# A change to a kernel

A Trainium2 kernel in raw Bass. Each change is traced through the code before it is run; then its result is given, and at the end why.

## The inputs

From the reference program:

~~~python
D_MODEL = 1024
BATCH = 1
SEQ = 256
DEPTH = 2
GRID_W = 64
CTX_LEN = 256
N_MIXERS = 2
N_SUB = 3
D_FF = 2816
MACARON_W = 0.5
NORM_EPS = 1e-6
GDN_DK = 128
GDN_DV = 128
GDN_HEADS = D_MODEL // GDN_DV
GDN_CONV = 5
GDN_CHUNK = 64
GDN_IN = 4 * D_MODEL + 4 * GDN_HEADS
DIFF_HD = 64
DIFF_VD = 2 * DIFF_HD
DIFF_HEADS = D_MODEL // DIFF_VD
DIFF_IN = 3 * D_MODEL
Q_BLOCK = 128
ROPE_BASE = 10000.0
N_GDN = (DEPTH + 1) // 2
N_DIFF = DEPTH // 2
kernel_name = 'hybrid_gdn_diffattn_macaron_dit'
F32 = jnp.float32
_drawn_inputs = setup_inputs
def setup_inputs(seed: int = 0) -> dict:
    key = jax.random.key(seed)
    ks = jax.random.split(key, 24)
    nrm = jax.random.normal
    D = D_MODEL
    dt = jnp.exp(jax.random.uniform(ks[12], (N_GDN, 2, GDN_HEADS), F32, math.log(1e-3), math.log(1e-1)))
    return {
        'x': nrm(ks[0], (BATCH, SEQ, D), F32),
        'c': nrm(ks[1], (BATCH, D), F32),
        'ctx': nrm(ks[2], (BATCH, CTX_LEN, D), F32),
        'c_ctx': nrm(ks[3], (D,), F32),
        'w_mod': nrm(ks[4], (DEPTH, D, N_SUB * 3 * D), F32) * (0.5 * D ** -0.5),
        'b_mod': nrm(ks[5], (DEPTH, N_SUB * 3 * D), F32) * 0.02,
        'norm_pre': 1.0 + 0.02 * nrm(ks[6], (DEPTH, N_SUB, D), F32),
        'norm_post': 1.0 + 0.02 * nrm(ks[7], (DEPTH, N_SUB, D), F32),
        'ffn_w_in': nrm(ks[8], (DEPTH, 2, D, 2 * D_FF), F32) * D ** -0.5,
        'ffn_w_out': nrm(ks[9], (DEPTH, 2, D_FF, D), F32) * D_FF ** -0.5,
        'gdn_w_in': nrm(ks[10], (N_GDN, D, GDN_IN), F32) * D ** -0.5,
        'gdn_conv': nrm(ks[11], (N_GDN, GDN_CONV, 3 * D), F32) * GDN_CONV ** -0.5,
        'gdn_A_log': jnp.log(jax.random.uniform(ks[13], (N_GDN, 2, GDN_HEADS), F32, 1.0, 16.0)),
        'gdn_dt_bias': dt + jnp.log(-jnp.expm1(-dt)),
        'gdn_o_gain': 1.0 + 0.02 * nrm(ks[14], (N_GDN, GDN_DV), F32),
        'gdn_w_out': nrm(ks[15], (N_GDN, D, D), F32) * D ** -0.5,
        'diff_w_in': nrm(ks[16], (N_DIFF, D, DIFF_IN), F32) * D ** -0.5,
        'diff_lambda': nrm(ks[17], (N_DIFF, 4, DIFF_HD), F32) * 0.1,
        'diff_subln': 1.0 + 0.02 * nrm(ks[18], (N_DIFF, DIFF_VD), F32),
        'diff_w_out': nrm(ks[19], (N_DIFF, D, D), F32) * D ** -0.5,
    }
def setup_inputs(seed=0):
    import zlib
    import numpy as np
    out = dict(_drawn_inputs(seed))
    spreads = {}
    factors = {'norm_pre': 4.066,
     'norm_post': 5.508,
     'gdn_o_gain': 8.0,
     'diff_lambda': 5.719,
     'diff_subln': 8.0}
    for name, (base, spread) in spreads.items():
        noise = np.random.default_rng([zlib.crc32(name.encode()), seed]).standard_normal(out[name].shape)
        drawn = base * np.exp(spread * noise) if base else spread * noise
        out[name] = __import__('jax').numpy.asarray(drawn.astype(out[name].dtype))
    for name, factor in factors.items():
        out[name] = (out[name] * factor).astype(out[name].dtype)
    return out
~~~

## The kernel

This version passes the check below. Parts that the changes do not touch are left out, as marked.

~~~python
import math
from contextlib import ExitStack, contextmanager
import numpy as np
import concourse.bass as bass
from concourse import mybir
F32 = mybir.dt.float32
ALU = mybir.AluOpType
ACT = mybir.ActivationFunctionType
AX_X = mybir.AxisListType.X
ds = bass.ds
P = 128
D = 1024
KC = D // P
LAT = 256
CTX = 256
TOK = CTX + LAT
# ... lines 17 to 20 left out
HEADS = 8
# ... lines 22 to 24 left out
HALF = 64
NC = TOK // P
# ... lines 27 to 42 left out
def constant_blocks():
# ... lines 44 to 55 left out
    rot = np.zeros((P, P))
    for k in range(0, P, 2):
        rot[k + 1, k] = -1.0
        rot[k, k + 1] = 1.0
    blocks["rot"] = rot
    half = HALF // 2
    inv = (np.float32(10000.0) ** (-np.arange(0, half, 2, dtype=np.float32) / np.float32(half))).astype(np.float32)
    tok = np.arange(LAT)
    ang = np.concatenate([(tok // GRID_W).astype(np.float32)[:, None] * inv,
                          (tok % GRID_W).astype(np.float32)[:, None] * inv], axis=-1)
    feat = (i % HALF) // 2
    blocks["cos"] = np.cos(ang).T[feat]
# ... lines 68 to 75 left out
class Steps:
    def __init__(self, eng, sem):
        self.eng, self.sem, self.n, self.i, self.stride = eng, sem, 0, None, 0
    def did(self, ins):
        ins.then_inc(self.sem, 1)
        self.n += 1
        return self.n + self.i * self.stride if self.i is not None else self.n
    def link(self, ins):
        self.eng.wait_ge(self.sem, self.did(ins))
    @contextmanager
    def loop(self, count, stride):
        with self.eng.Fori(0, count) as i:
            before = self.n
            self.i, self.stride = i, stride
            yield i
            assert self.n - before == stride, (self.n - before, stride)
        self.i, self.n = None, before + count * stride
SEMAPHORES = """
# ... lines 94 to 96 left out
 acc_done acc_freed silu_done scales_ready
 out_squared post_sum post_root
 x_squared square_summed pre_root h_ready
 act_steps dve_steps
 conv_done
 ab_turned b_sigmoid a_abs a_exp g_ready G_summed G_exp head_closed
 qk_squared v_fixed pack_fixed qk_sums qk_roots qk_normed kv_turned grams decays_spread
 kv_copied exps_done tail_done qdec_done kdec_done diffs_done decays_done incl_done intra_done o_normed m2_done
 t_turned t_copied p1_done p1_masked ty_done ty_updated
# ... lines 106 to 112 stand in the diff
def hybrid_backbone(nc, x, c, ctx_in, c_ctx, w_mod, b_mod, norm_pre, norm_post, ffn_w_in, ffn_w_out,
                    gdn_w_in, gdn_conv, gdn_A_log, gdn_dt_bias, gdn_o_gain, gdn_w_out,
                    diff_w_in, diff_lambda, diff_subln, diff_w_out, consts, out):
    places, n_const = constant_places()
    unit0, group0, mod0 = [], [], {}
    u = g = 0
    m = MOD_FIRST
    for n, (kind, _, _) in enumerate(SUBS):
        unit0.append(u)
        group0.append(g)
        u += UNITS[kind]
        g += GROUPS[kind]
# ... lines 125 to 128 left out
    ffns = [n for n, s in enumerate(SUBS) if s[0] == "ffn"]
    with ExitStack() as ctx:
        def sb(name, shape):
            return ctx.enter_context(nc.sbuf_tensor(name, shape, F32))
        S = {name: ctx.enter_context(nc.semaphore(name)) for name in SEMAPHORES}
        w_landed = [ctx.enter_context(nc.semaphore(f"w_landed{i}")) for i in range(SLOTS)]
        m_landed = [ctx.enter_context(nc.semaphore(f"m_landed{i}")) for i in range(MSLOTS)]
        bank = ctx.enter_context(nc.psum_tensor("bank", [P, 8, 512], F32))
# ... lines 137 to 139 left out
        big = sb("big", [P, 4 * KC, TOK])
# ... lines 141 to 149 left out
        lamv = sb("lamv", [P, 8])
        pack_w = 5 * 2 * NC
        pack = sb("pack", [P, HEADS, pack_w])
        lam_row = sb("lam_row", [P, 4 * HALF])
        alog = sb("alog", [P, 2 * HEADS])
        dtb = sb("dtb", [P, 2 * HEADS])
        eps_col = sb("eps_col", [P, 4])
        ROOM = 7464
        room = sb("room", [P, ROOM])
# ... lines 159 to 168 left out
        def k_(name):
            at, n = places[name]
            return cst[:, at:at + n]
        ident, ones = k_("ident"), k_("ones")
        flat_big = big[:, :, :].rearrange("p a b -> p (a b)")
        flat_hs = hs[:, :, :].rearrange("p a b -> p (a b)")
        carve = Carver(room, ROOM)
# ... lines 176 to 178 left out
        carve = Carver(room, ROOM)
        convp = carve(2, 2 * (LAT + 2 * PAD))
# ... lines 181 to 183 left out
        gate_t = carve(7, NC * 2 * HEADS)
        carve = Carver(room, ROOM)
# ... lines 186 to 198 left out
        carve = Carver(flat_hs, KC * TOK)
        expg = carve(2, TOK)
        m2t = carve(2, TOK)
        yy = carve(2, TOK)
        p1m = carve(2, TOK)
        carve = Carver(mring[:, :, :].rearrange("p a b -> p (a b)"), MSLOTS * D)
        sqk = carve(2, TOK)
        tt_ = carve(2, TOK)
        gt = carve(2, TOK)
        intra_odd = carve(2, TOK)
        carve = Carver(room, ROOM)
# ... lines 210 to 229 stand in the diff
                for par in range(2):
                    body(it * 2 + par, par, True)
            body(HEADS - 2, 0, True)
            body(HEADS - 1, 1, False)
        def chunks(a):
            return a.rearrange("p (n e) -> p n e", n=NC)
        def per_token(f, d, par):
            return hpack[par][:, (f * 2 + d) * NC:(f * 2 + d + 1) * NC].unsqueeze(2).to_broadcast([P, NC, P])
        def col(f, d, t, par):
            return hpack[par][:, (f * 2 + d) * NC + t:(f * 2 + d) * NC + t + 1]
# ... lines 240 to 247 left out
        def lo(n):
            return CTX if n >= 4 else 0
        def pre_lo(n):
            return CTX if n > 4 else 0
        def seg(first):
            both = [(slice(0, CTX), 1), (slice(CTX, TOK), 0)]
# ... lines 254 to 258 left out
        def _(sp):
# ... lines 260 to 276 left out
            for dst, src in ((alog[:, :], gdn_A_log), (dtb[:, :], gdn_dt_bias)):
                sp.dma_start(dst, src.rearrange("o d h -> o (d h)").to_broadcast([P, 2 * HEADS])
# ... lines 279 to 315 left out
        def _(pool):
            def mod_loads(l):
                with pool.Fori(0, 9) as v:
                    for k in range(KC):
                        pool.wait_ge(S["mod_started"], l * 9 * KC + v * KC + k + 1)
                        pool.dma_start(mring[:, k % MSLOTS, :], w_mod[l, k * P:(k + 1) * P, ds(v * D, D)]
                                       ).then_inc(m_landed[k % MSLOTS], 16)
            mod_loads(0)
            def of(sem, n, per, k):
                pool.wait_ge(S[sem], n * per + k)
            def v_fix(n):
                nc.gpsimd.tensor_copy(vfix, big[:, ds(n + 2 * KC, 1), :]).then_inc(S["v_fixed"], 1)
            def incl_decays(n, par):
                for d in range(2):
                    of("decays_done", n, 2, d + 1)
                    nc.gpsimd.tensor_tensor(chunks(intra[par][:, d, :]), chunks(gt[:, d, :]),
                                            k_(f"incl{d}").unsqueeze(1).to_broadcast([P, NC, P]), ALU.mult
                                            ).then_inc(S["incl_done"], 1)
            def decayed_qk(n):
                of("t_turned", n, 2, 2)
                of("exps_done", n, 2, 2)
                for d in range(2):
                    nc.gpsimd.tensor_tensor(qdec[:, d, :], qk_n[:, 1, :], expg[:, d, :], ALU.mult).then_inc(S["qdec_done"], 1)
                for d in range(2):
                    nc.gpsimd.tensor_tensor(kdec[:, d, :], qk_n[:, 0, :], expg[:, d, :], ALU.mult).then_inc(S["kdec_done"], 1)
            def one_head(h, par, more):
                of("kv_copied", h, 2, 2)
                of("pack_fixed", h, 1, 1)
                for d in range(2):
                    nc.gpsimd.tensor_tensor(chunks(ktail[:, d, :]), chunks(ktok), per_token(4, d, par),
                                            ALU.mult).then_inc(S["tail_done"], 1)
                if more:
                    of("head_closed", h, 1, 1)
                    v_fix(h + 1)
                    incl_decays(h + 1, 1 - par)
                    decayed_qk(h + 1)
                of("o_root", h, 1, 1)
                nc.gpsimd.tensor_tensor(osum, osum, orin, ALU.mult).then_inc(S["o_normed"], 1)
                of("o_normed", h, 1, 1)
                nc.gpsimd.tensor_tensor(big[:, ds(h + 2 * KC, 1), :], osum.unsqueeze(1), big[:, ds(h + 3 * KC, 1), :], ALU.mult
                                        ).then_inc(S["head_closed"], 1)
            pool.wait_ge(S["head_closed"], 1)
            v_fix(0)
            incl_decays(0, 0)
            decayed_qk(0)
# ... lines 361 to 372 stand in the diff
            turn = nc.tensor.transpose
            pe.wait_ge(S["consts_landed"], 16)
            pe.wait_ge(S["rows_landed"], N_SMALL * 16)
            for b, rows in enumerate(ROWS.values()):
                turn(bank[:, b, 0:rows], rows_in[0:rows, b, :], ident[0:rows, 0:rows]).then_inc(S["rows_turned"], 1)
            pe.wait_ge(S["x_landed"], 32)
            for k in range(KC):
                b = (5 + k) % 8
# ... lines 381 to 385 left out
            def mod_unit(i, k):
# ... lines 387 to 389 left out
                for q in range(4):
                    last = mm(bank[32 * q:32 * q + 2, 4, 0:256], cond[:, k, :],
# ... lines 392 to 403 left out
            def group(g, r, w, rhs, cols=TOK, rows=P, starts=False, ready=None):
                pe.wait_ge(S["acc_freed"], g + 1)
                n_k = w.shape[1]
                for k in range(n_k):
                    if ready is not None:
                        ready(k)
                    last = mm(bank[0:rows, r % 4, 0:cols], w[:, k, :], rhs(k), start=(k == 0), stop=(k == n_k - 1))
# ... lines 411 to 415 left out
            with pe.Fori(0, MOD_FIRST // KC) as i:
# ... lines 417 to 419 left out
            for n, (kind, l, j) in enumerate(SUBS):
# ... lines 421 to 427 left out
                if kind == "ffn":
# ... lines 429 to 453 left out
                    def out_four(it, with_mod):
                        for r in range(4):
# ... lines 456 to 458 left out
                            unit_wait(uo + it * 4 + r, uo + r)
# ... lines 460 to 470 left out
                if kind == "gdn":
                    with pe.Fori(0, 4) as it:
                        for r in range(4):
                            unit_wait(u0 + it * 4 + r, u0 + r)
# ... lines 475 to 490 left out
                    mm(bank[:, 6, 0:64], ones, gate_t[:, 2, :], start=True, stop=True).then_inc(S["G_summed"], 1)
                    def of(sem, n, per, k):
                        pe.wait_ge(S[sem], n * per + k)
# ... lines 494 to 530 left out
                    def one_head(h, par, more):
# ... lines 532 to 559 left out
                        for st in range(NC):
# ... lines 561 to 575 left out
                            for d in range(2):
                                if st:
                                    of("o_added", h, 8, 2 * (st - 1) + d + 1)
                                    mm(bank[:, 2 + d, 0:P], state[:, d, :], qdec[:, d, tc[d]], start=True, stop=False)
                                of("v_scaled", h, 8, 2 * st + d + 1)
                                if st < NC - 1:
                                    mm(bank[:, d, 2 * P:3 * P], ktail[:, d, tc[d]], vnew[:, d, :], start=True, stop=True
                                       ).then_inc(S["s_done"], 1)
                                if st == 0:
                                    of("intra_done", h, 2, 2)
                                mm(bank[:, 2 + d, 0:P], vnew[:, d, :], intra[par][:, d, tc[d]], start=(st == 0), stop=True
                                   ).then_inc(S["o_done"], 1)
                        if more:
# ... lines 589 to 591 left out
                        mm(bank[:, 6, :], ones, orin, start=True, stop=True).then_inc(S["o_sum"], 1)
                    pe.wait_ge(S["head_closed"], 1)
# ... lines 594 to 598 left out
                    heads_of(lambda n: pe.Fori(0, n), one_head)
                    pe.wait_ge(S["head_closed"], HEADS + 1)
                    uo, go = u0 + 17, g0 + 33
                    for r in range(4):
                        unit_wait(uo + r, uo + r)
                        for jj in range(2):
                            q = 2 * r + jj
                            group(go + q, go + q, slot(uo + r, KC, 256)[:, :, jj * P:(jj + 1) * P],
                                  lambda k: big[:, 2 * KC + k, :], starts=(jj == 0))
                if kind == "diff":
                    for part in range(2):
                        for r in range(4):
                            ux = u0 + part * 4 + r
                            unit_wait(ux, ux)
                            for jj in range(2):
                                g = g0 + part * 8 + 2 * r + jj
                                rhs = (lambda k: hs[:, k, CTX:TOK]) if part == 0 else (lambda k: hs[:, k, :])
                                group(g, g, slot(ux, KC, 256)[:, :, jj * P:(jj + 1) * P], rhs,
                                      cols=LAT if part == 0 else TOK, starts=(jj == 0), ready=h_wait if g == g0 else None)
                    for r in range(4):
                        ux = u0 + 8 + r
                        unit_wait(ux, ux)
                        for t in range(NC):
                            g = g0 + 16 + 4 * r + t
                            pe.wait_ge(S["acc_freed"], g + 1)
                            for k in range(KC):
                                last = mm(bank[:, g % 4, 0:256], hs[:, k, t * P:(t + 1) * P], slot(ux, KC, 256)[:, k, :],
                                          start=(k == 0), stop=(k == KC - 1))
# ... lines 627 to 657 stand in the diff
                        unit_wait(uo + r, uo + r)
                        for jj in range(2):
                            q = 2 * r + jj
                            group(go + q, go + q, slot(uo + r, KC, 256)[:, :, jj * P:(jj + 1) * P],
                                  lambda k: big[:, 3 * KC + k, 0:LAT], cols=LAT, starts=(jj == 0))
                pe.wait_ge(S["acc_freed"], group0[n] + GROUPS[kind] + 4)
                mm(bank[:, 6, c0:TOK], ones, ssq[:, c0:TOK], start=True, stop=True).then_inc(S["post_sum"], 1)
            for k in range(KC):
                pe.wait_ge(S["x_updated"], len(SUBS) * KC + k + 1)
                if k >= 4:
                    pe.wait_ge(S["y_copied"], k - 3)
                for t in range(2):
                    last = turn(bank[:, k % 4, t * P:(t + 1) * P], xs[:, k, CTX + t * P:CTX + (t + 1) * P], ident)
                last.then_inc(S["y_turned"], 1)
        @block.scalar
        def _(act):
            fn = nc.scalar.activation
            steps = Steps(act, S["act_steps"])
            def inv_root(dst, src, eps, scale):
                steps.link(fn(dst, src, ACT.Ln, bias=eps, scale=scale))
                return fn(dst, dst, ACT.Exp, scale=-0.5)
            act.wait_ge(S["params_ready"], len(ROWS))
            fn(cond[:, :, :].rearrange("p k v -> p v k"),
               cond_col[:, 0:16].rearrange("p (v k) -> p v k", v=2), ACT.Silu).then_inc(S["cond_ready"], 1)
            for n, (kind, l, j) in enumerate(SUBS):
                g0, c0, p0 = group0[n], lo(n), pre_lo(n)
                width = TOK - c0
                for k in range(KC):
# ... lines 686 to 688 left out
                    fn(sq[:, k % 2, p0:TOK], xs[:, k, p0:TOK], ACT.Square).then_inc(S["x_squared"], 1)
                act.wait_ge(S["square_summed"], (n + 1) * KC)
                inv_root(root[:, p0:TOK], bank[:, 7, p0:TOK], eps_col[:, 0:1], 1.0 / D).then_inc(S["pre_root"], 1)
                if kind == "ffn":
                    jj0 = ffns.index(n) * FC
                    def gates(i, r):
                        for jj in range(2):
                            act.wait_ge(S["acc_done"], g0 + i * 4 + jj + 1)
                            act.wait_ge(S["acc_freed"], g0 + i * 4 + 2 * jj + 2)
                            fn(sg[:, jj, 0:width], bank[:, (g0 + jj) % 4, 0:width], ACT.Silu).then_inc(S["silu_done"], 1)
                    with act.Fori(0, FC // 2) as i:
                        gates(i, 0)
                    go = g0 + 2 * FC
                if kind == "gdn":
                    def conv_chunk(i, q):
                        g = g0 + i * 8 + q
                        act.wait_ge(S["acc_done"], g + 1)
                        fn(conv_in[:, q % 2, :, PAD:PAD + LAT], bank[:, (g0 + q) % 4, :].rearrange("p (s t) -> p s t", s=2),
                           ACT.Copy).then_inc(S["acc_freed"], 1)
# ... lines 708 to 713 left out
                    for q in range(KC):
                        g = g0 + 24 + q
                        act.wait_ge(S["acc_done"], g + 1)
                        fn(big[:, 3 * KC + q, :], bank[:, g % 4, :], ACT.Silu).then_inc(S["acc_freed"], 1)
                    g = g0 + 32
                    act.wait_ge(S["acc_done"], g + 1)
                    fn(ab[0:32, :], bank[0:32, g % 4, :], ACT.Copy).then_inc(S["acc_freed"], 1)
# ... lines 721 to 726 left out
                    fn(alog[:, :], alog[:, :], ACT.Exp).then_inc(S["a_exp"], 1)
                    act.wait_ge(S["G_exp"], 1)
                    fn(gate_t[:, 4, :], bank[:, 6, 0:64], ACT.Exp)
                    fn(gate_t[:, 5, :], gate_t[:, 5, :], ACT.Exp).then_inc(S["G_exp"], 1)
                    def of(sem, n, per, k):
                        act.wait_ge(S[sem], n * per + k)
                    def qk_squares(n):
                        for a in range(2):
                            fn(sqk[:, a, :].unsqueeze(1), big[:, ds(n + a * KC, 1), :], ACT.Square).then_inc(S["qk_squared"], 1)
                    def qk_roots(n):
                        of("qk_sums", n, 1, 1)
                        inv_root(sqk[:, 0, :], bank[:, 6, :], eps_col[:, 1:2], float(P)).then_inc(S["qk_roots"], 1)
                        inv_root(sqk[:, 1, :], bank[:, 7, :], eps_col[:, 0:1], 1.0).then_inc(S["qk_roots"], 1)
                    def exps(n):
                        for d in range(2):
                            of("decays_spread", n, 2, d + 1)
                            fn(expg[:, d, :], bank[:, 6 + d, :], ACT.Exp).then_inc(S["exps_done"], 1)
                    def decays(n, par):
                        for d in range(2):
                            of("diffs_done", n, 2, d + 1)
                            fn(gt[:, d, :], gt[:, d, :], ACT.Exp).then_inc(S["decays_done"], 1)
                        of("kv_turned", n, 1, 1)
                        fn(vtok[par], bank[:, 6, :], ACT.Copy).then_inc(S["kv_copied"], 1)
                        fn(ktok, bank[:, 7, :], ACT.Copy).then_inc(S["kv_copied"], 1)
                    def first_t(n):
                        for d in range(2):
                            of("t_turned", n, 2, d + 1)
                            fn(tt_[:, d, :], bank[:, 4 + d, :], ACT.Copy).then_inc(S["t_copied"], 1)
                    def one_head(h, par, more):
                        if more:
                            of("m2_done", h, 2, 2)
                            qk_squares(h + 1)
                            qk_roots(h + 1)
                            of("kdec_done", h, 2, 2)
                            of("tail_done", h, 2, 2)
                            exps(h + 1)
                            decays(h + 1, 1 - par)
                        for st in range(NC):
                            for d in range(2):
                                of("v_done", h, 8, 2 * st + d + 1)
                                if st:
                                    of("o_done", h, 8, 2 * (st - 1) + d + 1)
                                fn(vnew[:, d, :], bank[:, d, P:2 * P], ACT.Copy, scale=col(2, d, WALK[d][st], par)
                                   ).then_inc(S["v_scaled"], 1)
                        of("o_added", h, 8, 8)
                        of("head_closed", h, 1, 1)
                        fn(orin, osum, ACT.Square).then_inc(S["o_squared"], 1)
                        if more:
                            first_t(h + 1)
                        of("o_sum", h, 1, 1)
                        inv_root(orin, bank[:, 6, :], eps_col[:, 0:1], 1.0 / P).then_inc(S["o_root"], 1)
                    act.wait_ge(S["head_closed"], 1)
                    qk_squares(0)
                    qk_roots(0)
                    exps(0)
                    decays(0, 0)
                    first_t(0)
                    @contextmanager
                    def pairs(n):
                        with steps.loop(n, 2 * 3) as it:
                            yield it
                    heads_of(pairs, one_head)
                    go = g0 + 33
                if kind == "diff":
                    for q in range(KC):
                        g = g0 + q
                        act.wait_ge(S["acc_done"], g + 1)
                        fn(big[:, q, 0:LAT], bank[:, g % 4, 0:LAT], ACT.Copy).then_inc(S["acc_freed"], 1)
                    for q in range(KC):
                        g = g0 + KC + q
                        act.wait_ge(S["acc_done"], g + 1)
                        fn(big[:, KC + q, :], bank[:, g % 4, :], ACT.Copy).then_inc(S["acc_freed"], 1)
                    for r in range(4):
                        for t in range(NC):
                            g = g0 + 16 + 4 * r + t
                            act.wait_ge(S["acc_done"], g + 1)
# ... lines 803 to 826 stand in the diff
                        act.wait_ge(S["acc_done"], go + i * 4 + r + 1)
                        act.wait_ge(S["acc_freed"], go + i * 4 + r + 3)
                        acc = bank[:, (go + r) % 4, 0:width].unsqueeze(1)
                        fn(hs[:, ds(i * 4 + r, 1), c0:TOK], acc, ACT.Copy)
                        fn(sq[:, r % 2, c0:TOK].unsqueeze(1), acc, ACT.Square).then_inc(S["out_squared"], 1)
                act.wait_ge(S["post_sum"], n + 1)
                inv_root(root[:, c0:TOK], bank[:, 6, c0:TOK], eps_col[:, 0:1], 1.0 / D).then_inc(S["post_root"], 1)
            for k in range(KC):
                act.wait_ge(S["y_turned"], k + 1)
                fn(y_out[:, :, k * P:(k + 1) * P], bank[:, k % 4, 0:2 * P].rearrange("p (t f) -> p t f", t=2),
                   ACT.Copy).then_inc(S["y_copied"], 1)
        @block.vector
        def _(dve):
            v_ = nc.vector
            steps = Steps(dve, S["dve_steps"])
            v_.memset(eps_col[:, 0:1], EPS).then_inc(S["unit_started"], SLOTS - 1)
            v_.memset(eps_col[:, 1:2], EPS * P).then_inc(S["mod_started"], MSLOTS - 1)
            steps.did(v_.memset(eps_col[:, 2:3], 1.0))
            for b, rows in enumerate(ROWS.values()):
                dve.wait_ge(S["rows_turned"], b + 1)
                v_.tensor_copy(prm[:, b, 0:rows], bank[:, b, 0:rows]).then_inc(S["params_ready"], 1)
# ... lines 848 to 852 left out
            v_.memset(lamv[:, 7:8], 0.0).then_inc(S["acc_freed"], 4)
# ... lines 854 to 856 left out
            def mod_columns(i, l):
                dve.wait_ge(S["m_turned"], i + 1)
                turned = bank[:, 5, 0:256].rearrange("p (t q v) -> p v q t", t=2, q=4)[:, 0:2]
                bias = b_mod_col[l][:, ds((i - l * 9) * KC, KC)].rearrange("p (q t) -> p q t", t=2)
                for v in range(2):
                    last = v_.tensor_tensor(modv[:, ds(i, 1), v, :].rearrange("p o (q t) -> p (o q) t", t=2),
                                            turned[:, v], bias, ALU.add)
                last.then_inc(S["m_ready"], 1)
            with dve.Fori(0, MOD_FIRST // KC) as i:
                mod_rows(i)
                mod_columns(i, 0)
            for n, (kind, l, j) in enumerate(SUBS):
# ... lines 869 to 879 left out
                dve.wait_ge(steps.sem, scales)
                with steps.loop(KC // 2, 2) as i:
# ... lines 882 to 884 left out
                    dve.wait_ge(steps.sem, done)
# ... lines 886 to 891 left out
                if kind == "ffn":
                    s0 = ffns.index(n) * FC
                    with dve.Fori(0, FC // 2) as i:
                        for jj in range(2):
                            dve.wait_ge(S["acc_done"], g0 + i * 4 + jj + 3)
                            dve.wait_ge(S["silu_done"], s0 + i * 2 + jj + 1)
                            v_.tensor_tensor(big[:, ds(i * 2 + jj, 1), 0:width], bank[:, (g0 + 2 + jj) % 4, 0:width].unsqueeze(1),
                                             sg[:, jj, 0:width].unsqueeze(1), ALU.mult).then_inc(S["acc_freed"], 2)
                    go = g0 + 2 * FC
                if kind == "gdn":
# ... lines 902 to 942 left out
                    last.then_inc(S["head_closed"], 1)
                    def of(sem, n, per, k):
                        dve.wait_ge(S[sem], n * per + k)
# ... lines 946 to 950 left out
                    def fix_pack(n, par):
                        v_.tensor_copy(hpack[par].unsqueeze(1), pack[:, ds(n, 1), :]).then_inc(S["pack_fixed"], 1)
# ... lines 953 to 964 left out
                    def bound_g():
                        for d in range(2):
                            dve.wait_ge(steps.sem, taken["g", d])
# ... lines 968 to 974 left out
                    def times_beta(par):
                        for d in range(2):
                            dve.wait_ge(steps.sem, taken["strict", d])
                            taken["beta", d] = steps.did(v_.tensor_tensor(chunks(sqk[:, d, :]), chunks(sqk[:, d, :]),
                                                                          per_token(2, d, par), ALU.mult))
                    def make_m2(n):
                        of("grams", n, 1, 1)
                        for d in range(2):
                            dve.wait_ge(steps.sem, taken["beta", d])
                            taken["m2", d] = steps.did(v_.tensor_tensor(chunks(m2t[:, d, :]), gram[:, :, 0, :], chunks(sqk[:, d, :]), ALU.mult))
                    def pair_m2(n):
                        of("incl_done", n, 2, 2)
                        for d in range(2):
                            dve.wait_ge(steps.sem, taken["m2", d])
                            taken["pair", d] = steps.did(v_.tensor_tensor(chunks(gt[:, d, :]), chunks(m2t[:, d, :]),
                                                                          over_chunks(f"pair{d}"), ALU.mult))
                    def first_y():
                        for d in range(2):
                            dve.wait_ge(steps.sem, taken["pair", d])
# ... lines 994 to 999 left out
                    def one_head(h, par, more):
                        if more:
                            fix_pack(h + 1, 1 - par)
                        for q, w in enumerate(LEVELS):
                            for d in range(2):
                                of("p1_done", h, 2 * n_lev, 2 * q + d + 1)
                                v_.tensor_tensor(chunks(p1m[:, d, :]), chunks(bank[:, d, :]), over_chunks(f"lev{d}_{w}"),
                                                 ALU.mult).then_inc(S["p1_masked"], 1)
# ... lines 1008 to 1025 left out
                        for st in range(NC):
                            for d in range(2):
                                if st:
                                    t = WALK[d][st]
                                    of("ks_done", h, 6, 2 * (st - 1) + d + 1)
                                    v_.tensor_tensor(r0[:, d, :], vtok[par][:, t * P:(t + 1) * P], bank[:, d, 0:P], ALU.subtract
                                                     ).then_inc(S["r_done"], 1)
                            if st < NC - 1:
                                for d in range(2):
                                    of("s_done", h, 6, 2 * st + d + 1)
                                    if st == 0:
                                        last = v_.tensor_copy(state[:, d, :], bank[:, d, 2 * P:3 * P])
                                    else:
                                        of("s_updated", h, 6, 2 * (st - 1) + d + 1)
                                        last = v_.scalar_tensor_tensor(state[:, d, :], state[:, d, :], col(3, d, WALK[d][st], par),
                                                                       bank[:, d, 2 * P:3 * P], ALU.mult, ALU.add)
                                    last.then_inc(S["s_updated"], 1)
                            if more:
                                [lambda: make_m2(h + 1), lambda: pair_m2(h + 1), first_y, lambda: make_intra(1 - par)][st]()
                            if st % 2:
                                of("o_added", h, 8, 2 * st)
                            for d in range(2):
                                t = WALK[d][st]
                                of("o_done", h, 8, 2 * st + d + 1)
                                o = osum[:, t * P:(t + 1) * P]
                                if st % 2:
                                    last = v_.tensor_tensor(o, o, bank[:, 2 + d, 0:P], ALU.add)
# ... lines 1053 to 1055 left out
                    dve.wait_ge(S["head_closed"], 1)
# ... lines 1057 to 1066 left out
                    @contextmanager
                    def pairs(n):
                        with steps.loop(n, 2 * 10) as it:
                            yield it
                    heads_of(pairs, one_head)
                    go = g0 + 33
                if kind == "diff":
                    lp = lam_row[:, :].rearrange("p (a b c) -> p a b c", a=2, b=2)
                    steps.link(v_.tensor_tensor(lam_prod[:, :, :], lp[:, :, 0, :], lp[:, :, 1, :], ALU.mult))
                    v_.tensor_reduce(lamv[:, 0:2], lam_prod[:, :, :], axis=AX_X, op=ALU.add).then_inc(S["lam_exp"], 1)
                    dve.wait_ge(S["lam_exp"], 2)
                    steps.link(v_.tensor_tensor(lamv[:, 4:5], lamv[:, 3:4], lamv[:, 2:3], ALU.subtract))
# ... lines 1079 to 1110 stand in the diff
                        if with_mod and r > 0:
                            vec = it * 3 + (mod0[n] // KC + r - 1)
                            mod_rows(vec)
                            mod_columns(vec, 0 if mod0[n] // KC < 9 else 1)
                        dve.wait_ge(S["out_squared"], n * KC + it * 4 + r + 1)
                        dve.wait_ge(S["acc_freed"], go + it * 4 + r + 4)
                        v_.tensor_tensor(ssq[:, c0:TOK], ssq[:, c0:TOK], sq[:, r % 2, c0:TOK], ALU.add
                                         ).then_inc(S["acc_freed"], 1)
                n_mod = MOD_INSIDE.get(n, 0) // 24
                if n_mod:
                    with dve.Fori(0, n_mod) as it:
                        out_four(it, True)
                if n_mod < 2:
                    with dve.Fori(n_mod, 2) as it:
                        out_four(it, False)
                dve.wait_ge(S["post_root"], n + 1)
                with steps.loop(KC // 2, 2) as i:
                    for r in range(2):
                        done = steps.did(v_.tensor_tensor(hs[:, ds(i * 2 + r, 1), c0:TOK], hs[:, ds(i * 2 + r, 1), c0:TOK],
                                                          root[:, c0:TOK].unsqueeze(1), ALU.mult))
                    dve.wait_ge(steps.sem, done)
                    for r in range(2):
                        for cols, v in seg(c0):
                            last = v_.scalar_tensor_tensor(xs[:, ds(i * 2 + r, 1), cols], hs[:, ds(i * 2 + r, 1), cols],
                                                           post_scale[:, n, v, ds(i * 2 + r, 1)], xs[:, ds(i * 2 + r, 1), cols],
                                                           ALU.mult, ALU.add)
# ... lines 1137 to 1140 left out
def kernel(**inputs):
# ... lines 1142 to 1147 left out
    for name in _INS:
        a = _np.ascontiguousarray(inputs[name])
        arrays[f"in_{name}"] = a
        args.append(nc.dram_tensor(f"in_{name}", a.shape, _mybir.dt.from_np(a.dtype), kind="ExternalInput").ap())
    consts = _np.concatenate(list(constant_blocks().values()), axis=1)
    arrays["in_consts"] = consts
    args.append(nc.dram_tensor("in_consts", consts.shape, _mybir.dt.from_np(consts.dtype), kind="ExternalInput").ap())
    args.append(nc.dram_tensor("out_0", (1, LAT, D), _mybir.dt.float32, kind="ExternalOutput").ap())
# ... lines 1156 to 1158 left out
~~~

## The check

Each version is built for the chip and then run in the instruction-level simulator with its race detector on. The run must end, and the outputs must be finite and agree with the reference within bounds. A version can fail by a data race, a semaphore race, a deadlock, NaN or inf, wrong values, a read of memory that it has not written, or a refusal by the build. The simulator fills memory that was never written with NaN and refuses most reads of bytes that still belong to an earlier tile.

## Change 1, to the kernel above

~~~diff
--- before.py
+++ after.py
@@ -106,7 +106,7 @@
  ks_done r_done v_done v_scaled o_done o_added s_done s_updated
  o_squared o_sum o_root
  lam_exp
- qk_fixed turned_back rotated scores_done max_done probs_done mixed_done a_turned a_copied
+ k_fixed turned_back rotated scores_done max_done probs_done mixed_done a_turned a_copied
  attn_done attn_squared attn_sum attn_root
  y_turned y_copied out_landed
 """.split()
@@ -210,20 +210,19 @@
         carve(7464 - 1024)
         intra = [carve(2, TOK), intra_odd]
         carve = Carver(room, ROOM)
-        qraw = carve(2, LAT)
-        kall = carve(TOK)
         qrot = carve(LAT)
         rtmp = carve(2, LAT)
         rtmp2 = carve(2, LAT)
-        vhead = carve(NC, P)
+        vhead = [carve(NC, P), carve(NC, P)]
+        kall = [carve(TOK), carve(TOK)]
         amix = carve(2, TOK)
         at_ = carve(NC, LAT)
-        stat = carve(24)
+        stat = [carve(24), carve(24)]
         oat = carve(LAT)
         rat = carve(LAT)
         lam_prod = amix[:, 0, 0:2 * HALF].rearrange("p (a b) -> p a b", a=2)
         carve = Carver(flat_hs, KC * TOK)
-        probs = carve(4, TOK)
+        probs = [carve(4, TOK), carve(4, TOK)]
         v_rows = flat_big[:, 2 * KC * TOK:3 * KC * TOK].rearrange("p (t d) -> p t d", t=NC)
         def heads_of(loop, body):
             with loop(HEADS // 2 - 1) as it:
@@ -361,12 +360,22 @@
             heads_of(lambda n: pool.Fori(0, n), one_head)
             pool.wait_ge(S["head_closed"], HEADS + 1)
             mod_loads(1)
-            with pool.Fori(0, HEADS) as h:
-                pool.wait_ge(S["head_closed"], h + (HEADS + 2))
-                nc.gpsimd.tensor_copy(qraw[:, 0, :], big[:, ds(h, 1), 0:LAT]).then_inc(S["qk_fixed"], 1)
-                nc.gpsimd.tensor_copy(qraw[:, 1, :], big[:, ds(h + KC, 1), CTX:TOK]).then_inc(S["qk_fixed"], 1)
-                nc.gpsimd.tensor_copy(kall[:, 0:CTX], big[:, ds(h + KC, 1), 0:CTX]).then_inc(S["qk_fixed"], 1)
-                nc.gpsimd.tensor_copy(vhead, v_rows[:, :, ds(h * P, P)]).then_inc(S["v_fixed"], 1)
+            def kv_fix(n, par):
+                nc.gpsimd.tensor_copy(kall[par][:, 0:CTX].unsqueeze(1), big[:, ds(n + KC, 1), 0:CTX]).then_inc(S["k_fixed"], 1)
+                nc.gpsimd.tensor_copy(vhead[par], v_rows[:, :, ds(n * P, P)]).then_inc(S["v_fixed"], 1)
+            def head_leaves(n):
+                of("attn_root", n, 1, 1)
+                nc.gpsimd.tensor_tensor(big[:, ds(n + 3 * KC, 1), 0:LAT], oat.unsqueeze(1), rat.unsqueeze(1), ALU.mult
+                                        ).then_inc(S["head_closed"], 1)
+            pool.wait_ge(S["head_closed"], HEADS + 2)
+            kv_fix(0, 0)
+            kv_fix(1, 1)
+            with pool.Fori(0, HEADS // 2 - 1) as it:
+                for par in range(2):
+                    head_leaves(it * 2 + par)
+                    kv_fix(it * 2 + (par + 2), par)
+            head_leaves(HEADS - 2)
+            head_leaves(HEADS - 1)
         @block.tensor
         def _(pe):
             mm = nc.tensor.matmul
@@ -627,31 +636,40 @@
                                 if k == 0 and t == 0:
                                     last.then_inc(S["unit_started"], 1)
                             last.then_inc(S["acc_done"], 1)
-                    with pe.Fori(0, HEADS) as h:
-                        def each(sem, per, k):
-                            pe.wait_ge(S[sem], h * per + k)
-                        pe.wait_ge(S["head_closed"], h + (HEADS + 2))
-                        each("qk_fixed", 3, 3)
-                        mm(bank[:, 0, :], k_("rot"), qraw.rearrange("p a b -> p (a b)"), start=True, stop=True
-                           ).then_inc(S["turned_back"], 1)
-                        each("rotated", 2, 2)
+                    def of(sem, n, per, k):
+                        pe.wait_ge(S[sem], n * per + k)
+                    def turn_back(n):
+                        mm(bank[:, 0, 0:LAT].unsqueeze(1), k_("rot"), big[:, ds(n, 1), 0:LAT], start=True, stop=True)
+                        mm(bank[:, 0, LAT:2 * LAT].unsqueeze(1), k_("rot"), big[:, ds(n + KC, 1), CTX:TOK],
+                           start=True, stop=True).then_inc(S["turned_back"], 1)
+                    def scores(n, par):
+                        of("k_fixed", n, 1, 1)
+                        of("rotated", n, 2, 2)
                         for t in range(2):
                             for m in range(2):
                                 rows = slice(m * HALF, (m + 1) * HALF)
-                                mm(bank[:, 4 + 2 * t + m, :], qrot[rows, t * P:(t + 1) * P], kall[rows, :],
-                                   start=True, stop=True).then_inc(S["scores_done"], 1)
+                                mm(bank[:, 4 + 2 * t + m, :], qrot[rows, t * P:(t + 1) * P], kall[par][rows, :], start=True, stop=True).then_inc(S["scores_done"], 1)
+                    def one_head(h, par, more):
+                        if more:
+                            turn_back(h + 1)
                         for t in range(2):
-                            each("mixed_done", 2, t + 1)
+                            of("mixed_done", h, 2, t + 1)
                             for kt in range(NC):
                                 last = turn(bank[:, 2 + t, kt * P:(kt + 1) * P], amix[:, t, kt * P:(kt + 1) * P], ident)
                             last.then_inc(S["a_turned"], 1)
-                        each("a_copied", 2, 2)
+                        if more:
+                            scores(h + 1, 1 - par)
+                        of("a_copied", h, 2, 2)
                         pe.wait_ge(S["v_fixed"], h + (HEADS + 1))
                         for kt in range(NC):
-                            last = mm(bank[:, 1, 0:LAT], vhead[:, kt, :], at_[:, kt, :], start=(kt == 0), stop=(kt == NC - 1))
+                            last = mm(bank[:, 1, 0:LAT], vhead[par][:, kt, :], at_[:, kt, :], start=(kt == 0), stop=(kt == NC - 1))
                         last.then_inc(S["attn_done"], 1)
-                        each("attn_squared", 1, 1)
-                        mm(bank[:, 0, 0:LAT], ones, rat, start=True, stop=True).then_inc(S["attn_sum"], 1)
+                        of("attn_squared", h, 1, 1)
+                        mm(bank[:, 1, LAT:2 * LAT], ones, rat, start=True, stop=True).then_inc(S["attn_sum"], 1)
+                    pe.wait_ge(S["head_closed"], HEADS + 2)
+                    turn_back(0)
+                    scores(0, 0)
+                    heads_of(lambda n: pe.Fori(0, n), one_head)
                     pe.wait_ge(S["head_closed"], 2 * HEADS + 2)
                     uo, go = u0 + 12, g0 + 32
                     for r in range(4):
@@ -803,24 +821,32 @@
                             fn(v_rows[:, t, r * 256:(r + 1) * 256], bank[:, g % 4, 0:256], ACT.Copy).then_inc(S["acc_freed"], 1)
                     act.wait_ge(S["lam_exp"], 1)
                     fn(lamv[:, 2:4], lamv[:, 0:2], ACT.Exp).then_inc(S["lam_exp"], 1)
-                    with steps.loop(HEADS, 1) as h:
-                        def each(sem, per, k):
-                            act.wait_ge(S[sem], h * per + k)
+                    def of(sem, n, per, k):
+                        act.wait_ge(S[sem], n * per + k)
+                    def exps(n, par):
+                        for k in range(4):
+                            of("max_done", n, 4, k + 1)
+                            fn(probs[par][:, k, :], bank[:, 4 + k, :], ACT.Exp, bias=stat[par][:, 4 + k:5 + k], scale=HALF ** -0.5,
+                               accum_out=stat[par][:, 8 + k:9 + k]).then_inc(S["probs_done"], 1)
+                    def one_head(h, par, more):
                         for t in range(2):
-                            for m in range(2):
-                                k = 2 * t + m
-                                each("max_done", 4, k + 1)
-                                fn(probs[:, k, :], bank[:, 4 + k, :], ACT.Exp, bias=stat[:, 4 + k:5 + k], scale=HALF ** -0.5,
-                                   accum_out=stat[:, 8 + k:9 + k]).then_inc(S["probs_done"], 1)
-                        for t in range(2):
-                            each("a_turned", 2, t + 1)
+                            of("a_turned", h, 2, t + 1)
                             fn(at_[:, :, t * P:(t + 1) * P], bank[:, 2 + t, :].rearrange("p (k q) -> p k q", k=NC),
                                ACT.Copy).then_inc(S["a_copied"], 1)
-                        each("attn_done", 1, 1)
-                        fn(oat, bank[:, 1, 0:LAT], ACT.Copy)
+                        if more:
+                            exps(h + 1, 1 - par)
+                        of("attn_done", h, 1, 1)
+                        act.wait_ge(S["head_closed"], h + (HEADS + 2))
+                        fn(oat, bank[:, 1, 0:LAT], ACT.Copy, scale=lamv[:, 6:7])
                         fn(rat, bank[:, 1, 0:LAT], ACT.Square).then_inc(S["attn_squared"], 1)
-                        each("attn_sum", 1, 1)
-                        inv_root(rat, bank[:, 0, 0:LAT], eps_col[:, 0:1], 1.0 / P).then_inc(S["attn_root"], 1)
+                        of("attn_sum", h, 1, 1)
+                        inv_root(rat, bank[:, 1, LAT:2 * LAT], eps_col[:, 0:1], 1.0 / P).then_inc(S["attn_root"], 1)
+                    exps(0, 0)
+                    @contextmanager
+                    def pairs(n):
+                        with steps.loop(n, 2) as it:
+                            yield it
+                    heads_of(pairs, one_head)
                     go = g0 + 32
                 with act.Fori(0, 2) as i:
                     for r in range(4):
@@ -1079,32 +1105,45 @@
                     v_.tensor_scalar(lamv[:, 5:6], lamv[:, 4:5], -LAM_INIT, None, ALU.add)
                     v_.tensor_scalar(lamv[:, 6:7], cond_col[:, 17:18], 1.0 - LAM_INIT, None, ALU.mult
                                      ).then_inc(S["head_closed"], 1)
-                    with steps.loop(HEADS, 2 + 4 + 2 * 3) as h:
-                        def each(sem, per, k):
-                            dve.wait_ge(S[sem], h * per + k)
-                        each("qk_fixed", 3, 3)
-                        steps.did(v_.tensor_tensor(rtmp, qraw, k_("cos").unsqueeze(1).to_broadcast([P, 2, LAT]), ALU.mult))
-                        each("turned_back", 1, 1)
+                    def of(sem, n, per, k):
+                        dve.wait_ge(S[sem], n * per + k)
+                    def rotary(n, par):
+                        q, k = big[:, ds(n, 1), 0:LAT], big[:, ds(n + KC, 1), CTX:TOK]
+                        steps.did(v_.tensor_tensor(rtmp[:, 0:1, :], q, k_("cos").unsqueeze(1), ALU.mult))
+                        steps.did(v_.tensor_tensor(rtmp[:, 1:2, :], k, k_("cos").unsqueeze(1), ALU.mult))
+                        of("turned_back", n, 1, 1)
                         steps.link(v_.tensor_tensor(rtmp2, bank[:, 0, :].rearrange("p (a b) -> p a b", a=2),
                                                     k_("sin").unsqueeze(1).to_broadcast([P, 2, LAT]), ALU.mult))
                         v_.tensor_tensor(qrot, rtmp[:, 0, :], rtmp2[:, 0, :], ALU.add).then_inc(S["rotated"], 1)
-                        v_.tensor_tensor(kall[:, CTX:TOK], rtmp[:, 1, :], rtmp2[:, 1, :], ALU.add).then_inc(S["rotated"], 1)
+                        v_.tensor_tensor(kall[par][:, CTX:TOK], rtmp[:, 1, :], rtmp2[:, 1, :], ALU.add).then_inc(S["rotated"], 1)
+                    def maxima(n, par):
                         for k in range(4):
-                            each("scores_done", 4, k + 1)
-                            steps.link(v_.reduce_max(stat[:, k:k + 1], bank[:, 4 + k, :], AX_X))
-                            v_.tensor_scalar(stat[:, 4 + k:5 + k], stat[:, k:k + 1], -HALF ** -0.5, None, ALU.mult
+                            of("scores_done", n, 4, k + 1)
+                            steps.link(v_.reduce_max(stat[par][:, k:k + 1], bank[:, 4 + k, :], AX_X))
+                            v_.tensor_scalar(stat[par][:, 4 + k:5 + k], stat[par][:, k:k + 1], -HALF ** -0.5, None, ALU.mult
                                              ).then_inc(S["max_done"], 1)
+                    def one_head(h, par, more):
+                        st, pr = stat[par], probs[par]
                         for t in range(2):
-                            each("probs_done", 4, 2 * t + 2)
-                            steps.link(v_.reciprocal(stat[:, 12 + 2 * t:14 + 2 * t], stat[:, 8 + 2 * t:10 + 2 * t]))
-                            steps.did(v_.tensor_scalar(stat[:, 16 + t:17 + t], stat[:, 13 + 2 * t:14 + 2 * t], lamv[:, 5:6], None, ALU.mult))
-                            steps.link(v_.tensor_scalar(amix[:, t, :], probs[:, 2 * t, :], stat[:, 12 + 2 * t:13 + 2 * t], None, ALU.mult))
-                            v_.scalar_tensor_tensor(amix[:, t, :], probs[:, 2 * t + 1, :], stat[:, 16 + t:17 + t], amix[:, t, :],
+                            of("probs_done", h, 4, 2 * t + 2)
+                            steps.link(v_.reciprocal(st[:, 12 + 2 * t:14 + 2 * t], st[:, 8 + 2 * t:10 + 2 * t]))
+                            steps.did(v_.tensor_scalar(st[:, 16 + t:17 + t], st[:, 13 + 2 * t:14 + 2 * t], lamv[:, 5:6], None, ALU.mult))
+                            steps.link(v_.tensor_scalar(amix[:, t, :], pr[:, 2 * t, :], st[:, 12 + 2 * t:13 + 2 * t], None, ALU.mult))
+                            v_.scalar_tensor_tensor(amix[:, t, :], pr[:, 2 * t + 1, :], st[:, 16 + t:17 + t], amix[:, t, :],
                                                     ALU.mult, ALU.add).then_inc(S["mixed_done"], 1)
-                        each("attn_root", 1, 1)
-                        v_.scalar_tensor_tensor(big[:, ds(h + 3 * KC, 1), 0:LAT], oat.unsqueeze(1), lamv[:, 6:7], rat.unsqueeze(1),
-                                                ALU.mult, ALU.mult).then_inc(S["head_closed"], 1)
+                        if more:
+                            rotary(h + 1, 1 - par)
+                            maxima(h + 1, 1 - par)
+                    rotary(0, 0)
+                    maxima(0, 0)
+                    @contextmanager
+                    def pairs(n):
+                        with steps.loop(n, 2 * (2 * 3 + 3 + 4)) as it:
+                            yield it
+                    heads_of(pairs, one_head)
                     go = g0 + 32
+                if kind != "ffn":
+                    dve.wait_ge(S["head_closed"], HEADS + 1 if kind == "gdn" else 2 * HEADS + 2)
                 steps.link(v_.memset(ssq[:, :], 0.0))
                 def out_four(it, with_mod):
                     for r in range(4):
~~~

### Trace

1. The hunks, in order.
 - Semaphores: `qk_fixed` becomes `k_fixed`, so the count is unchanged.
 - Carving: `qraw` goes; `vhead`, `kall`, `stat` and `probs` become pairs.
 - Pool: `kv_fix` and `head_leaves`, with heads 0 and 1 fetched ahead.
 - PE: `turn_back` reads `big` directly into bank 0; `scores` uses banks 4 to 7; the sum of squares moves from bank 0 to bank 1, columns 256 to 511.
 - ACT: `exps` runs one head ahead, and `oat` is scaled by `lamv[:, 6:7]`.
 - DVE: `rotary` and `maxima` run one head ahead, the closing product leaves this engine, and a `head_closed` wait precedes the `ssq` memset.

2. Space. In `room`: 256 + 512 + 512 + 1024 + 1024 + 1024 + 1024 + 48 + 256 + 256 = 5936 of 7464 floats. `probs` takes 2 × 4 × 512 = 4096 floats, and `flat_hs` holds `KC * TOK` = 4096. It fills exactly and stays inside.

3. Does `probs[1]` overwrite an `hs` still being read? The V projection on PE reads `hs` before `scores(0, 0)`. ACT writes probs only after `max_done`, which follows `scores_done`, and PE matmuls complete in program order. At the end, ACT refills `hs` only after `acc_done`, behind `pe.wait_ge(S["head_closed"], 2 * HEADS + 2)`. Both ends are held.

4. `head_closed` values. GDN ends at 1 + 8 = 9, the DVE lambda step makes 10, and the Pool heads make 11 to 18. The new DVE wait is 9 after GDN and 18 after diff, both reachable without DVE. ACT for head h waits h + 10: 10 at h = 0, 13 at h = 3, 17 at h = 7, which is exactly "head h-1 has left". The DVE increment and Pool's are ordered, since Pool first waits for 10 and DVE now waits for 9.

5. Other counts. `heads_of` gives heads 0 to 5 in three trips, then 6 and 7. Pool's loop does leaves 0 to 5 and fixes 2 to 7, then leaves 6 and 7. `v_fixed` is 8 after GDN and PE waits h + 9, so head 7 needs 16 and gets it. `k_fixed` is n + 1. The DVE step stride per head is 6 in mixing, 3 in `rotary` and 4 in `maxima`, so 13, and 26 per pair equals `2 * (2 * 3 + 3 + 4)`. ACT has one link per head and stride 2. The assertion holds.

6. Can the pipeline lock? For head 0, PE issues `turn_back(1)`, waits `mixed_done` for head 0, transposes, then waits `rotated` for head 1. DVE finishes mix 0, then rotates head 1 with `turned_back` = 2 already given. `scores(1)` follows, then `maxima(1)` and `exps(1)`. ACT gave `a_copied` before `exps`, so PE reaches `attn_done`, and ACT then continues to `attn_root`. Scores for h+1 need `k_fixed` for h+1, which follows `head_leaves(h-1)`, already enabled by `attn_root` of h-1. Head 7 skips all lookahead. No cycle exists.

7. Bank 0. `turn_back(h+1)` could hit DVE's read for head h. PE has passed `of("rotated", n, 2, 2)` in `scores(h)`, and `rotated` comes after the linked read of bank 0. The second start=True clears written bits over the bank, but the first half is a finished single-matmul group, and the Trainium skill's PSUM page says bits are cleared and not data. The values survive.

8. Bank 1. The sum matmul waits `attn_squared`, after ACT's Copy and Square, so ACT is off the bank. The next head's attention matmul waits for its `a_copied`, issued by ACT after the previous `inv_root` read; ACT is strict FIFO. Its start flag clears only bits.

9. Banks 4 to 7. `scores(h+1)` comes after `mixed_done` 2 of head h, which needs all four `probs_done`, hence both readers done. In `maxima`, DVE moves on to bank 5+k while ACT reads 4+k: different banks. Banks 2 and 3 are rewritten after PE's wait for both `a_copied`.

10. Shared single buffers.
 - `qrot`: rewritten after `maxima(h)` waited four `scores_done`.
 - `amix`: mix h+1 follows `scores_done` of h+1, issued behind the transposes of h.
 - `at_`: ACT rewrites it after `attn_done` of h.
 - `oat`, `rat`: could ACT overwrite them while Pool multiplies? `act.wait_ge(S["head_closed"], h + (HEADS + 2))` stands before the Copy, so head h-1's product has completed.

11. Paired buffers. `kv_fix(h+2, par)` follows `attn_root` of h, behind both PE's scores on `kall[par]` and its product on `vhead[par]`. DVE writes the other columns of `kall[par]` for h+2 only after `scores_done` of h. ACT's `exps(h+2)` writes `probs[par]` and `stat[par]` after `max_done` of h+2, later on DVE than mix h. Columns 8 to 11 of `stat` had no reset between heads before, so `accum_out` overwrites, and `stat[1]` needs none.

12. Removed waits: DVE lost `qk_fixed` and `attn_root`. Does it read `lamv[:, 5:6]`, written without a step, safely? `rotary(0)` waits `turned_back`, which PE gives after `head_closed` 10, attached to the following DVE write. Does DVE read `big` early? It waited `lam_exp` 2, which ACT raises behind all its copies. PE reads `big` behind 10, carrying that order. ACT reads `lamv[:, 6:7]` behind 10 too.

13. Operands. `turn_back` output and moving operand are both [128, 1, 256] fp32, the output within one bank. A register offset on a PE moving operand appears in no printed line before this; the Trainium skill does not say it is barred, and other engines take `ds` on `big`. This stays a residual risk. Pool touches only SBUF. Copy with a pointer scale is already used for `vnew`. The `rtmp[:, 0:1, :]` shapes match.

14. Values. Attention scaled by `lamv` 6 times `rat` equals the old triple product; `rat` still comes from the unscaled square. Rotation of q and of the latent k is unchanged.

15. Weighing. No certain or possible fault was found. The riskiest new access is ACT's overwrite of `oat` and `rat` beside Pool's read, closed by the `head_closed` wait of h + 10; next comes the dynamic moving operand in `turn_back`. The version is expected to pass.

Verdict before the run: it passes the check (chance of passing: 86 in 100).

### Result

The version passed the check.

## Why change 1 passed

A near version failed with a data race:

~~~text
RaceCondition: Single-core race (core 0)
WRITE(room) without proper synchronization with prior op WRITE(room) which is Pool instruction #259, but this WRITE is only synchronized with Pool instructions through #258.
Prior Instruction I-889 :  PL TensorCopy out=[dt.float32@room_set+1792:[[7464, 128], [1, 512]]] in=[dt.float32@big_set:R[Pool_tmp_898][[16384, 128], [1024, 4], [1, 128]]]  update:S[v_fixed]++1
Current Instruction I-9140 : DVE Memset out=[dt.float32@room_set+2048:[[7464, 128], [1, 512]]] mode=Const constant=0  update:S[dve_steps]++1
~~~

From that version to this one:

~~~diff
--- before.py
+++ after.py
@@ -1143,4 +1143,6 @@
                     heads_of(pairs, one_head)
                     go = g0 + 32
+                if kind != "ffn":
+                    dve.wait_ge(S["head_closed"], HEADS + 1 if kind == "gdn" else 2 * HEADS + 2)
                 steps.link(v_.memset(ssq[:, :], 0.0))
                 def out_four(it, with_mod):
~~~

The weak place is the scratch memory after the last attention head. The old DVE loop waited for `attn_root`, behind PE's `v_fixed` wait, and wrote the closing product itself. The change moves that product to Pool, so after head 7 DVE's last Pool-derived order comes from `scores_done`, which implies PE's `of("k_fixed", n, 1, 1)`. That covers the `kall` copy in `kv_fix(7, 1)`, but not the `vhead` copy after it.

The near message fits this: ordered through Pool #258, but not #259, the copy with `update:S[v_fixed]++1`. Its output starts at room+1792. The carve gives `vhead[1]` the floats 1792 to 2303 (256 + 512 + 512 + 512 before it). The DVE memset covers 2048 to 2559, so 256 floats overlap. That it is `v_.memset(ssq[:, :], 0.0)` is likely: the carving of `ssq` is not printed.

The added `dve.wait_ge(S["head_closed"], ...)` waits for 18 after diff. The eighteenth increment is Pool's product for head 7, which follows `attn_root`, `attn_done` and hence PE's wait for `v_fixed` 16. It also orders the memset after all reads of that scratch. The deciding rule, that an overlapping write by another engine must be synchronized with the earlier write, comes from the message.

On a chip. No chip run of this version is shown, and a pass in the simulator leaves that open.

The trace in hindsight. The forecast was right, but the deciding risk was not closed. Step 1 saw the `head_closed` wait before the `ssq` memset and step 4 counted it. Step 12 listed the lost `attn_root` wait but asked only about `lamv` and `big`, and step 15 named `oat` and `rat` instead. Step 4's "both reachable without DVE" is false: 18 includes DVE's own tenth increment and needs its `mixed_done`, both issued before the wait. Step 11's order for `kall[par]` holds: head h+1 uses `kall[1 - par]`, and DVE next writes `kall[par]` for h+2, in `rotary(h + 2, par)`, after `maxima(h + 1)` has waited for the `scores_done` of h+1, so the buffer is safe. The recounted sums hold: 5936 floats, 4096 floats, stride 26. Step 13's doubt about a register offset on the moving operand is settled for the build and simulator.

To carry over. When a change moves an engine's last product to another engine, check what the first engine next writes into shared scratch, and whether its remaining waits cover every prefetch copy, not just the first of each pair.
